# A change to a kernel

A Trainium2 kernel in raw Bass. Each change is traced through the code before it is run; then its result is given, and at the end why.

## The inputs

From the reference program:

~~~python
D_MODEL = 1024
BATCH = 1
SEQ = 512
DEPTH = 2
D_FF = 2816
DN_ALPHA = (2.0 * DEPTH) ** 0.25
DN_BETA = (8.0 * DEPTH) ** -0.25
LN_EPS = 1e-5
N_MOD = 9
RG_WIDTH = D_MODEL
RG_BLOCKS = 16
RG_BLOCK = RG_WIDTH // RG_BLOCKS
CONV_W = 4
RG_C = 8.0
GLA_HEADS = 4
GLA_DK = (D_MODEL // 2) // GLA_HEADS
GLA_DV = D_MODEL // GLA_HEADS
GLA_RANK = 16
GLA_TAU = 16.0
GLA_CHUNK = 64
EVEN_SPLITS = (RG_WIDTH, RG_WIDTH, GLA_HEADS * GLA_DK, GLA_HEADS * GLA_DK,
               GLA_HEADS * GLA_DV, GLA_HEADS * GLA_DV, GLA_RANK)
EVEN_OFFSETS = tuple(int(o) for o in np.cumsum(EVEN_SPLITS)[:-1])
EVEN_IN = sum(EVEN_SPLITS)
EVEN_MIX = RG_WIDTH + GLA_HEADS * GLA_DV
MLA_HEADS = 8
MLA_NOPE = 128
MLA_ROPE = 64
MLA_V = 128
MLA_Q_RANK = 256
MLA_KV_RANK = 128
MLA_QBLOCK = 128
ROPE_THETA = 10000.0
ODD_IN = MLA_Q_RANK + MLA_KV_RANK + MLA_ROPE
N_EVEN = (DEPTH + 1) // 2
N_ODD = DEPTH // 2
F32 = jnp.float32
GRID_W = 64
CTX_LEN = 256
HEAD_DIM = 64
D_CONV = 512
CONV_K = 31
def setup_inputs(seed=0):
    out = dict(first_inputs(seed))
    for name, value in second_inputs(seed + 1).items():
        if name != "x":
            out[name + "_2"] = value
    return out
def setup_inputs(seed=0):
    import zlib
    import numpy as np
    out = dict(_drawn_inputs(seed))
    spreads = {}
    factors = {'mod_b': 5.251,
     'conv_b': 7.623,
     'rg_ba': 8.0,
     'rg_bx': 8.0,
     'gla_wa2': 3.562,
     'gla_ba': 8.0,
     'gla_norm_g': 8.0,
     'q_norm_g': 8.0,
     'kv_norm_g': 8.0,
     'ctx_2': 4.102,
     'norm_g_2': 8.0,
     'b_ada_2': 5.991,
     'conv_b_2': 8.0,
     'cln_g_2': 8.0,
     'cln_b_2': 8.0,
     'na_q_norm_2': 8.0,
     'na_k_norm_2': 8.0,
     'na_rpb_2': 8.0,
     'wa_q_norm_2': 8.0,
     'wa_k_norm_2': 8.0,
     'wa_sink_2': 8.0}
    for name, (base, spread) in spreads.items():
        noise = np.random.default_rng([zlib.crc32(name.encode()), seed]).standard_normal(out[name].shape)
        drawn = base * np.exp(spread * noise) if base else spread * noise
        out[name] = jnp.asarray(drawn.astype(out[name].dtype))
    for name, factor in factors.items():
        out[name] = (out[name] * factor).astype(out[name].dtype)
    return out
~~~

## The kernel

This version passes the check below. Parts that the changes do not touch are left out, as marked.

~~~python
from contextlib import ExitStack
import numpy as np
import concourse.bass as bass
from concourse import mybir
F32 = mybir.dt.float32
F32R = mybir.dt.float32r
I32 = mybir.dt.int32
ALU = mybir.AluOpType
ACT = mybir.ActivationFunctionType
D = 1024
S = 512
NT = 8
LN_EPS = 1e-5
EPS = 1e-6
ALPHA = 4.0 ** 0.25
# ... lines 16 to 22 stand in the diff
    ("conv2_w", 248), ("conv2_b", 8), ("cln_g", 8), ("cln_b", 8), ("na_q", 2), ("na_k", 2), ("wa_q", 2),
    ("wa_k", 2), ("sink", 16), ("freq", 1),
]
CONST = [("ones", 128), ("bones", 128), ("rax", 128), ("ident", 128), ("rmla", 128), ("cmask", 512),
# ... lines 27 to 34 left out
CONST_AT, NCONST = places(CONST)
class Lin:
    def __init__(self, name, tensor, idx, mgs, kt, k0, mt, kch, split, low, toks):
        self.name, self.tensor, self.idx, self.mgs, self.kt, self.k0 = name, tensor, idx, list(mgs), kt, k0
# ... lines 39 to 42 left out
    def first(self, m):
        return self.slab0 + (m // self.mt) * len(self.cuts)
    def ahead(self, m):
        last, n = self.first(m) + len(self.cuts) - 1, self.first(m)
# ... lines 47 to 66 left out
        self.slot, self.before = None, None
# ... lines 68 to 98 left out
    for k0 in (0, 4):
# ... lines 100 to 204 left out
        assert key not in self.at, key
# ... lines 206 to 224 left out
def _build(nc, a, out, ctx):
    te, ve, se, ge, sy = nc.tensor, nc.vector, nc.scalar, nc.gpsimd, nc.sync
    ev = Events(nc, ctx)
    at, newest = ev.at, ev.newest
    def sig(*key):
        return ev.count_up(1, key)
    def dsig(*key):
        return ev.count_up(16, key)
    def prev(engine):
        return newest[engine]
    def close(engine, phase):
        at[(engine + "_end", phase)] = newest[engine]
    def sb(name, n, dt=F32):
        return ctx.enter_context(nc.sbuf_tensor(name, [128, n], dt))
    cols = sb("cols", NCOL)
    const = sb("const", NCONST)
    modc = sb("modc", 144)
# ... lines 242 to 248 stand in the diff
        base = o0 // 8 * 8
        key = (base, o1, dt == F32R)
        if key not in cuts:
            i = len(cuts)
            with ExitStack() as inner:
                if base:
                    inner.enter_context(nc.sbuf_tensor(f"before{i}", [128, base], F32))
                cuts[key] = inner.enter_context(nc.sbuf_tensor(f"cut{i}", [128, o1 - base], dt))
        return cuts[key][:, o0 - base:o1 - base]
    def ar(o0, o1):
        return cut(o0, o1, F32)
    def rr(o0, o1):
        return cut(o0, o1, F32R)
    PS = [ctx.enter_context(nc.psum_tensor(f"ps{i}", [128, 512], F32)) for i in range(8)]
    def col(name, i=0, n=1):
        return cols[:, COL_AT[name][0] + i:COL_AT[name][0] + i + n]
    def con(name, i=0, n=None):
        o, w = CONST_AT[name]
        return const[:, o + i:o + i + (w if n is None else n)]
    def region(off, nt, n):
        return ar(off, off + nt * n).rearrange("p (t n) -> p t n", n=n)
# ... lines 270 to 273 left out
    def epsc(v):
        return small[:, 0:1] if v == LN_EPS else small[:, 1:2]
    ones, ident, one_col = con("ones"), con("ident"), small[:, 2:3]
# ... lines 277 to 284 left out
    first = [ar(F0 + 2 * D * t, F0 + 2 * D * (t + 1)) for t in range(8)]
# ... lines 286 to 298 left out
    QT, KT, VT, LR = region(F0, 4, 512), region(F0 + 2048, 4, 512), region(F0 + 4096, 4, 1024), region(F0 + 8192, 4, 512)
# ... lines 300 to 307 left out
    CQ = region(F0, 4, 512)
    QN = region(F0 + 2048, NT, 512)
    QP = region(F0 + 6144, 4, 512)
    KN = region(F0 + 8192, NT, 512)
    VM = region(F0 + 12288, 4, 1024)
    posb = ar(F0 + 16384, F0 + 16896).bitcast(I32)
    UT = [ar(23040 + 512 * i, 23040 + 512 * (i + 1)) for i in range(16)]
# ... lines 315 to 322 left out
    AG = region(P0 + 4 * CPW, 4, 768)
    Y = region(P0, NT, 768)
    P1 = P0 + 6324
    NQ, NK, NV = region(P1, 4, 768), region(P1 + 3072, 4, 768), region(P1 + 6144, 6, 512)
# ... lines 327 to 341 stand in the diff
        return UH[:, k, g[0]:g[1]], UL[:, k, g[0]:g[1]]
# ... lines 343 to 380 left out
    def sp_linear(name):
        L = LIN[name]
# ... lines 383 to 412 left out
        for _ in range(n):
# ... lines 414 to 436 left out
    bank_until, turn, bank, kept = [None] * 8, [0], {}, set()
    def pe_take(until):
        while turn[0] % 8 in kept:
            turn[0] += 1
        b = turn[0] % 8
        turn[0] += 1
        if bank_until[b] is not None:
            te.wait_ge(*(yield bank_until[b]))
        bank_until[b] = until
        return b
    def pe_weights(n):
        te.wait_ge(*(yield low_of(n) if SLABS[n].lin.split else raw_of(n)))
    def pe_linear(name, x, groups, until, ready, after=None, beside=None):
        L = LIN[name]
# ... lines 451 to 477 left out
    def pe_linear_tok(name, x, until, ready, ncol=256, c0s=(0,)):
# ... lines 479 to 520 left out
    def nothing(m):
        return
        yield
    def pe_sum(parts, lhs, n, until, key):
        b = bank[key] = yield from pe_take(until)
        for i, (t, ready) in enumerate(parts):
# ... lines 527 to 544 left out
        for i, (v, key) in enumerate(((cb, "d_cb"), (cb2, "d_c2"), (cc, "d_cc"))):
# ... lines 546 to 561 left out
        se.activation(e, e, ACT.Exp, scale=-1.0).then_inc(*sig("a_lam", 1))
# ... lines 563 to 606 left out
        ve.scalar_tensor_tensor(out=q, in0=p, scalar=2.0, in1=q, op0=ALU.mult, op1=ALU.add).then_inc(*sig("v_lam", 7))
# ... lines 608 to 621 left out
        name, tile0, _ = [x for x in ffn_parts(l, f, half) if x[1] <= tile][-1]
# ... lines 623 to 809 left out
    def dve_ln(tag, h, m, last=4):
# ... lines 811 to 876 left out
        for k0 in (0, 4):
# ... lines 878 to 991 left out
        for k0 in (0, 4):
# ... lines 993 to 1023 left out
        for k0 in (0, 4):
# ... lines 1025 to 1171 left out
            ve.tensor_tensor_scan(bc, con("cmask"), LR[:, h, :], 0.0, ALU.mult, ALU.add).then_inc(*sig("v_bc", h))
# ... lines 1173 to 1245 left out
    def pe_rope(i, x, ready, n, r):
        b = bank["p_rp", i] = yield from pe_take(("v_rp0", i))
        te.wait_ge(*(yield ready))
# ... lines 1249 to 1260 left out
    def mla_jobs():
        out = []
        for h in range(8):
            r = slice(64 * (h % 2), 64 * (h % 2) + 64)
# ... lines 1265 to 1272 stand in the diff
        for name in ab("oi"):
            after = (lambda m: pe_ln(u, "B") if m == 0 else nothing(m)) if name[-1] == "A" else None
# ... lines 1275 to 1288 left out
    def act_odd():
# ... lines 1290 to 1305 left out
        for i in range(2):
            se.wait_ge(*(yield "p_cs", i))
            se.activation(TA[2 + i], PS[bank["p_cs", i]][:, :], ACT.Sqrt, bias=epsc(LN_EPS),
                          scale=D / (256, 128)[i]).then_inc(*sig("a_cstd", i))
# ... lines 1310 to 1370 left out
    def pool_odd():
# ... lines 1372 to 1374 left out
        for t in range(NT):
            ge.wait_ge(*(yield "a_oh", t))
            ge.tensor_tensor(UL[:, t, :], QN[:, t, :], UH[:, t, :].bitcast(F32), ALU.subtract).then_inc(*sig("g_ol", t))
        yield from pool_tail(("oo",), "o", (1, 2))
    def sp_odd():
        for name in ab("oi"):
            yield from sp_linear(name)
        sy.wait_ge(*(yield "v_x", "f10", 0))
# ... lines 1383 to 1418 stand in the diff
        for i in range(n + 3):
# ... lines 1420 to 1488 stand in the diff
    def act_ctx():
# ... lines 1490 to 1522 left out
    def act_mod(l, key, src, n, off, o):
# ... lines 1524 to 1527 left out
        for t in range(NT):
            se.wait_ge(*(yield "v_rn", key, t))
            se.activation(NH[:, t, off:off + n], t512[o + t % 2][:, 0:n], ACT.Identity, bias=adac[:, i + 24 * l + t:i + 24 * l + t + 1],
                          scale=ca[:, t:t + 1]).then_inc(*sig("a_nh", key, t))
# ... lines 1532 to 1536 left out
        ve.scalar_tensor_tensor(out=ca, in0=ad[:, 8:16], scalar=1.0, in1=col("norm_g", 8 * l, 8), op0=ALU.add,
                                op1=ALU.mult).then_inc(*sig("v_ca", key))
# ... lines 1539 to 1561 left out
    def nready(l, both):
        def ready(k, gi):
# ... lines 1564 to 1569 left out
    def pe_head_sums(key, groups, o):
        for gi, g in enumerate(groups):
            n = g[1] - g[0]
# ... lines 1573 to 1595 stand in the diff
            for gi, g in enumerate(groups):
                n = g[1] - g[0]
# ... lines 1598 to 1604 stand in the diff
                ve.wait_ge(*(yield "p_hb", key, t, gi))
                xt = x[:, t, g[0]:g[1]]
                ve.scalar_tensor_tensor(out=xt, in0=xt, scalar=gcol, in1=PS[bank["p_hb", key, t, gi]][:, 0:g[1] - g[0]],
# ... lines 1608 to 1611 left out
    def act_wk_norm(l, gi):
        n0, n1 = GR[gi]
        se.wait_ge(*(yield "p_hb", ("wq", l), 3, 0))
# ... lines 1615 to 1618 left out
        se.activation(t512[0][:, 0:n1 - n0], WK[:, 0, n0:n1], ACT.Square).then_inc(*sig("a_wsq", l, gi))
        se.wait_ge(*(yield "p_ws", l, gi))
        se.activation(t512[1][:, 0:n1 - n0], PS[bank["p_ws", l, gi]][:, 0:n1 - n0], ACT.Sqrt, bias=epsc(EPS),
                      scale=1.0 / 64).then_inc(*sig("a_wstd", l, gi))
# ... lines 1623 to 1628 left out
        ve.scalar_tensor_tensor(out=WK[:, 0, n0:n1], in0=WK[:, 0, n0:n1], scalar=gq[:, 3:4], in1=r, op0=ALU.mult,
                                op1=ALU.mult).then_inc(*sig("v_wn", l, gi))
# ... lines 1631 to 1640 left out
    def dve_taps(l, n, tiles_made=4):
        plan = taps_of(l)
        for _ in range(n):
            if taps_done[l] >= len(plan) or plan[taps_done[l]][0] >= tiles_made:
                return
            t, c0, w, h0, j0 = plan[taps_done[l]]
            taps_done[l] += 1
            o = AG[:, t, h0:h0 + w]
            for j in range(j0, min(j0 + 4, 31)):
                x, c = CP[:, t, c0 + j:c0 + j + w], col("conv2_w", 124 * l + 4 * j + t)
                if j == 0:
                    ve.wait_ge(*(yield "v_cp", l, t, 0))
                    ve.tensor_scalar(o, x, c, col("conv2_b", 4 * l + t), ALU.mult, ALU.add).then_inc(*sig("v_tap", l, t, h0, j))
                else:
                    ve.wait_ge(*prev("v"))
                    ve.scalar_tensor_tensor(out=o, in0=x, scalar=c, in1=o, op0=ALU.mult, op1=ALU.add).then_inc(*sig("v_tap", l, t, h0, j))
# ... lines 1657 to 1703 left out
    def dve_conv_norm(l):
        for c0, n, h0, g in spans(l):
# ... lines 1706 to 1710 left out
            ve.reciprocal(t512[2][:, 0:n], t512[2][:, 0:n]).then_inc(*sig("v_cr", l, h0))
            ve.wait_ge(*prev("v"))
            for t in range(4):
# ... lines 1714 to 1716 left out
                ve.tensor_tensor(o, o, t512[2][:, 0:n], ALU.mult).then_inc(*sig("v_cn2", l, h0, t))
    def act_branch(l, tag, groups, close_to):
        def epilogue(m):
            for gi, g in enumerate(groups):
# ... lines 1721 to 1725 left out
                se.activation(t512[i][:, 0:n], PS[bank[(tag, l), m, gi]][:, 0:n], ACT.Silu).then_inc(*sig("a_gate", tag, l, m, gi))
                se.wait_ge(*(yield "v_bp", tag, l, m, gi))
# ... lines 1728 to 1733 stand in the diff
                ve.wait_ge(*(yield "a_gate", tag, l, m, gi))
                tb = t512[i][:, 0:n]
# ... lines 1736 to 1761 left out
    def dve_merge(l, i, ms, groups):
        for m in ms:
# ... lines 1764 to 1775 left out
            yield from dve_linear(("merge", l, i, m), nothing)
            yield from dve_linear(("proj", l, i, m), epilogue)
    def pool_merge(l, i, ms):
# ... lines 1779 to 1818 stand in the diff
            yield from pe_rms(key, 512 if key[0] == "x" else 256, 0 if key[0] == "x" else 5)
# ... lines 1820 to 1825 left out
# ... lines 1826 to 1848 stand in the diff
        yield from pe_wk_norm(l, 1)
        yield from pe_merge(l, 1, [3], QG, ready)
        for t in range(4):
            yield from pe_rope((l, t), WQ[:, t, 0:512], ("v_hn", ("wq", l), t, 0), 512, con("rax"))
            yield from pe_merge(l, 1, [4 + t], QG, ready)
# ... lines 1854 to 1860 stand in the diff
        yield from pe_linear(("wo", l), nrhs, QG, lambda m, gi: ("v_out", l, m, gi), lambda k, gi: [(("v_yl", "g_yl2")[k % 2], l, k)])
    def act_second(l):
        QG, full = groups_of(l), l == 0
        nq = QG[-1][1]
        for key in sums_of(l):
            x = key[0] == "x"
            if l == 0:
                ready = lambda t: ("v_x", "f11", "B", t)
            else:
                ready = lambda t: ("v_out", 0, t, 0 if x else 1)
# ... lines 1871 to 1873 left out
        def glu(m):
            if m % 2:
                t = m // 2
                se.wait_ge(*(yield "p_mm", ("glu", l), m))
                for gi, (c0, n, h0, g) in enumerate(spans(l)):
                    if t >= 2:
                        se.wait_ge(*(yield "v_cp", l, t - 2, gi))
                    se.activation(t512[2 * gi + t % 2][:, 0:n], PS[bank[("glu", l), m, gi]][:, 0:n], ACT.Sigmoid).then_inc(*sig("a_glu", l, t, gi))
        def to(dst, name, kind, groups, fn=ACT.Copy):
# ... lines 1883 to 1888 left out
        def tok(name, dst, ncol, d0, kind):
            yield from act_slabs(LIN[name].ahead(0))
            for t in range(6):
                se.wait_ge(*(yield "p_mm", name, t, 0))
                se.activation(dst[:, t, d0:d0 + ncol], PS[bank[name, t, 0]][:, 0:ncol], ACT.Copy).then_inc(*sig(*kind, t))
# ... lines 1894 to 1896 left out
        yield from act_linear(("nk", l), to(NK, ("nk", l), "a_nk", GR))
        se.wait_ge(*(yield "v_cp", l, 3, len(QG) - 1))
# ... lines 1899 to 1907 stand in the diff
            se.wait_ge(*(yield "v_b0", l, t))
            se.activation(BH[:, t, 0:nq], BF[t % 2][:, 0:nq], ACT.Copy).then_inc(*sig("a_bh0", l, t))
# ... lines 1910 to 1913 left out
        yield from act_linear(("wq", l), to(WQ, ("wq", l), "a_wq", QG))
# ... lines 1915 to 1921 stand in the diff
        yield from act_wk_norm(l, 0)
# ... lines 1923 to 1929 stand in the diff
        se.wait_ge(*(yield "p_end", ("merged", l)))
        for m in range(NT):
            se.wait_ge(*(yield "v_y", l, 2, m, len(QG) - 1))
            se.activation(NH[:, m, 0:nq], Y[:, m, 0:nq], ACT.Copy).then_inc(*sig("a_yh2", l, m))
        yield from act_linear(("wo", l), nothing)
    def dve_second(l):
        QG, full = groups_of(l), l == 0
# ... lines 1937 to 1939 left out
        for i, nme in enumerate(("na_q", "na_k", "wa_q", "wa_k")):
            ve.tensor_scalar(gq[:, i:i + 1], col(nme, l), 0.125 if i % 2 == 0 else 1.0, None, ALU.mult).then_inc(*sig("v_gq", l, i))
# ... lines 1942 to 1965 left out
        yield from dve_linear(("nk", l), taps(3))
# ... lines 1967 to 1978 stand in the diff
# ... lines 1979 to 1992 left out
# ... lines 1993 to 1999 stand in the diff
# ... lines 2000 to 2004 left out
        for t in range(4):
            yield from dve_rope((l, t), WQ[:, t, 0:512], 512, con("cosx"), con("sinx"), t512[2], t512[3])
# ... lines 2007 to 2013 stand in the diff
# ... lines 2014 to 2024 left out
        QG = groups_of(l)
# ... lines 2026 to 2046 left out
    def sp_second(l):
        for name in (("glu", l), ("nq", l), ("nk", l), ("nv", l, 0), ("nv", l, 1)):
# ... lines 2049 to 2058 stand in the diff
            yield from sp_linear(("proj", l, 0, m))
        for name in (("ngate", l), ("wq", l), ("wk", l), ("wv", l)):
# ... lines 2061 to 2154 left out
def _consts():
# ... lines 2156 to 2180 left out
    out["sinx"][:] = np.sin(ang)
# ... lines 2182 to 2191 stand in the diff
    j = np.arange(64)[:, None]
# ... lines 2193 to 2234 left out
    kv = g["w_kv_up"][0].reshape(128, 8, 256)
# ... lines 2236 to 2281 left out
    build(nc, aps, out)
# ... lines 2283 to 2289 stand in the diff
    out = nc.dram_tensor("out_x", (D, S), F32, kind="ExternalOutput").ap()
# ... lines 2291 to 2294 left out
~~~

## The check

Each version is built for the chip and then run in the instruction-level simulator with its race detector on. The run must end, and the outputs must be finite and agree with the reference within bounds. A version can fail by a data race, a semaphore race, a deadlock, NaN or inf, wrong values, a read of memory that it has not written, or a refusal by the build. The simulator fills memory that was never written with NaN and refuses most reads of bytes that still belong to an earlier tile.

## Change 1, to the kernel above

~~~diff
--- before.py
+++ after.py
@@ -16,7 +16,7 @@
 NEG = -1e30
 NRAW = 3
 MRING = 3
-ARENA = 49000
+ARENA = 52800
 COLS = [
     ("mod_b", 144), ("ln_g", 48), ("ln_b", 48), ("conv_w", 32), ("conv_b", 8), ("rg_ba", 8), ("rg_bx", 8),
     ("rg_lam", 8), ("gla_ba", 4), ("gla_g", 2), ("q_g", 2), ("kv_g", 1), ("norm_g", 16), ("b_ada", 48),
@@ -242,7 +242,7 @@
     adac = sb("adac", 96)
     deriv = sb("deriv", 144)
     small = sb("small", 4)
-    st = sb("st", 16)
+    st = sb("st", 32)
     cuts = {}
     def cut(o0, o1, dt):
         assert o1 <= ARENA, (o0, o1)
@@ -327,15 +327,16 @@
     BH, BL = rregion(P1 + 3072, 4, 768)
     SG = region(P1 + 6144, 4, 768)
     Z0 = P1 + 9216
-    WQ, WK, WV = region(P1, 4, 768), region(Z0 + 4096, 1, 768), region(Z0 + 4864, 6, 128)
-    SBUFS = [ar(Z0 + 768 * i, Z0 + 768 * (i + 1)) for i in range(3)]
-    PBUFS = [ar(Z0 + 768 * i, Z0 + 768 * (i + 1)) for i in range(3, 5)]
-    tt_sb = ar(Z0 + 3840, Z0 + 5632)
-    assert Z0 + 5632 <= ARENA
-    t512 = [ar(Z0 + 512 * i, Z0 + 512 * (i + 1)) for i in range(11)]
+    SBUFS = [region(Z0 + 1536 * i, 2, 768) for i in range(3)]
+    PBUFS = [region(Z0 + 1536 * i, 2, 768) for i in range(3, 5)]
+    Z1 = Z0 + 7680
+    tt_sb = [ar(Z1, Z1 + 1792), ar(13312, 13312 + 1792)]
+    assert Z1 + 1792 <= ARENA
+    WQ, WK, WV = region(P1, 4, 768), region(Z1, 1, 768), region(Z1 + 768, 6, 128)
+    t512 = [ar(Z0 + 512 * i, Z0 + 512 * (i + 1)) for i in range(15)]
     BF = [ar(Z0 + 768 * i, Z0 + 768 * (i + 1)) for i in range(2)]
-    sel = [const[:, CONST_AT["rmla"][0] + 8 * t:CONST_AT["rmla"][0] + 8 * t + 8] for t in range(4)]
-    back = [const[0:8, CONST_AT["cmask"][0] + 128 * t:CONST_AT["cmask"][0] + 128 * t + 128] for t in range(4)]
+    sel = const[:, CONST_AT["rmla"][0]:CONST_AT["rmla"][0] + 32]
+    back = [const[32 * t:32 * t + 32, CONST_AT["cmask"][0]:CONST_AT["cmask"][0] + 128] for t in range(4)]
     gq = deriv[:, 96:100]
     GR = [(0, 512), (512, 768)]
     def urhs(k, g):
@@ -1265,8 +1266,8 @@
             for qb in range(4):
                 w, q = (qb + 1) * 128, slice(qb * 128, qb * 128 + 128)
                 out.append(dict(
-                    init=-3e38, scale=192.0 ** -0.5, sink=None, bufs=(UT[8:12], UT[12:14]), rows=(0, 128), out=QN[:, h, q],
-                    scores=[(w, [(QN[:, h, q], KN[:, h, 0:w]), (QP[r, h // 2, q], CQ[r, 3, 0:w])], con("causal", 512 - w, w), None)],
+                    scale=192.0 ** -0.5, bufs=(UT[8:12], UT[12:14]), out=QN[:, h, q],
+                    scores=(w, [(QN[:, h, q], KN[:, h, 0:w]), (QP[r, h // 2, q], CQ[r, 3, 0:w])], con("causal", 512 - w, w)),
                     v=[VM[:, k, h * 128:(h + 1) * 128] for k in range(qb + 1)]))
         return out
     def pe_odd(u):
@@ -1383,36 +1384,30 @@
         sy.dma_start(posb, a["positions"].to_broadcast([128, S])).then_inc(*dsig("d_pos"))
         for name in [("qn",), ("qp",), ("kn",), ("vu",)] + ab("oo"):
             yield from sp_linear(name)
-    def chunks(J):
-        n = sum(w for w, _, _, _ in J["scores"]) // 128
-        return [(b0, min(n, b0 + 4)) for b0 in range(0, n, 4)]
     def pe_attention(tag, jobs):
         n = len(jobs)
         for i in range(n + 3):
             if i < n:
-                for gi, (w, pairs, _, _) in enumerate(jobs[i]["scores"]):
-                    b = bank["p_s", tag, i, gi] = yield from pe_take(("v_max", tag, i, gi))
-                    for k, (lh, rh) in enumerate(pairs):
-                        ins = te.matmul(PS[b][:, 0:w], lh, rh, start=k == 0, stop=k == len(pairs) - 1)
-                    ins.then_inc(*sig("p_s", tag, i, gi))
+                w, pairs, _ = jobs[i]["scores"]
+                b = bank["p_s", tag, i] = yield from pe_take(("v_max", tag, i))
+                for k, (lh, rh) in enumerate(pairs):
+                    ins = te.matmul(PS[b][:, 0:w], lh, rh, start=k == 0, stop=k == len(pairs) - 1)
+                ins.then_inc(*sig("p_s", tag, i))
             if 0 <= i - 2 < n:
                 J = jobs[i - 2]
                 sbuf = J["bufs"][0][(i - 2) % len(J["bufs"][0])]
                 te.wait_ge(*(yield "v_p", tag, i - 2))
-                for ci, (b0, b1) in enumerate(chunks(J)):
-                    b = bank["p_t", tag, i - 2, ci] = yield from pe_take((("a_pt", "v_pt")[ci], tag, i - 2))
-                    for k in range(b0, b1):
-                        ins = te.transpose(PS[b][:, (k - b0) * 128:(k - b0 + 1) * 128], sbuf[:, k * 128:(k + 1) * 128], ident)
-                    ins.then_inc(*sig("p_t", tag, i - 2, ci))
+                b = bank["p_t", tag, i - 2] = yield from pe_take(("a_pt", tag, i - 2))
+                for k in range(J["scores"][0] // 128):
+                    ins = te.transpose(PS[b][:, k * 128:(k + 1) * 128], sbuf[:, k * 128:(k + 1) * 128], ident)
+                ins.then_inc(*sig("p_t", tag, i - 2))
             if 0 <= i - 3 < n:
                 J = jobs[i - 3]
                 pbuf = J["bufs"][1][(i - 3) % len(J["bufs"][1])]
                 b = bank["p_pv", tag, i - 3] = yield from pe_take(("a_av", tag, i - 3))
-                for ci in range(len(chunks(J))):
-                    te.wait_ge(*(yield ("a_pt", "v_pt")[ci], tag, i - 3))
-                p0, p1 = J["rows"]
+                te.wait_ge(*(yield "a_pt", tag, i - 3))
                 for k, vk in enumerate(J["v"]):
-                    ins = te.matmul(PS[b][p0:p1, 0:128], vk, pbuf[:, k * 128:(k + 1) * 128], start=k == 0, stop=k == len(J["v"]) - 1)
+                    ins = te.matmul(PS[b][:, 0:128], vk, pbuf[:, k * 128:(k + 1) * 128], start=k == 0, stop=k == len(J["v"]) - 1)
                 ins.then_inc(*sig("p_pv", tag, i - 3))
     def act_attention(tag, jobs):
         n = len(jobs)
@@ -1420,69 +1415,152 @@
             if i < n:
                 J = jobs[i]
                 sbuf = J["bufs"][0][i % len(J["bufs"][0])]
-                at_, nm, sm, es = sum(x[0] for x in J["scores"]), *[st[:, 4 * (i % 4) + k:4 * (i % 4) + k + 1] for k in (1, 2, 3)]
+                w, nm, sm = J["scores"][0], *[st[:, 4 * (i % 4) + k:4 * (i % 4) + k + 1] for k in (1, 2)]
                 se.wait_ge(*(yield "v_nmax", tag, i))
-                se.activation(sbuf[:, 0:at_], sbuf[:, 0:at_], ACT.Exp, bias=nm, accum_out=sm).then_inc(*sig("a_exp", tag, i))
-                if J["sink"] is not None:
-                    se.activation(es, J["sink"], ACT.Exp, bias=nm).then_inc(*sig("a_sink", tag, i))
+                se.activation(sbuf[:, 0:w], sbuf[:, 0:w], ACT.Exp, bias=nm, accum_out=sm).then_inc(*sig("a_exp", tag, i))
             if 0 <= i - 2 < n:
                 J = jobs[i - 2]
-                pbuf = J["bufs"][1][(i - 2) % len(J["bufs"][1])]
-                b0, b1 = chunks(J)[0]
-                se.wait_ge(*(yield "p_t", tag, i - 2, 0))
+                pbuf, w = J["bufs"][1][(i - 2) % len(J["bufs"][1])], J["scores"][0]
+                se.wait_ge(*(yield "p_t", tag, i - 2))
                 if i - 2 >= len(J["bufs"][1]):
                     se.wait_ge(*(yield "p_pv", tag, i - 2 - len(J["bufs"][1])))
-                se.activation(pbuf[:, 0:b1 * 128], PS[bank["p_t", tag, i - 2, 0]][:, 0:b1 * 128], ACT.Copy).then_inc(*sig("a_pt", tag, i - 2))
+                se.activation(pbuf[:, 0:w], PS[bank["p_t", tag, i - 2]][:, 0:w], ACT.Copy).then_inc(*sig("a_pt", tag, i - 2))
             if 0 <= i - 3 < n:
-                J = jobs[i - 3]
-                p0, p1 = J["rows"]
                 se.wait_ge(*(yield "p_pv", tag, i - 3))
-                se.activation(J["out"], PS[bank["p_pv", tag, i - 3]][p0:p1, 0:128], ACT.Copy).then_inc(*sig("a_av", tag, i - 3))
-    def dve_attention(tag, jobs, between=lambda i: nothing(i)):
+                se.activation(jobs[i - 3]["out"], PS[bank["p_pv", tag, i - 3]][:, 0:128], ACT.Copy).then_inc(*sig("a_av", tag, i - 3))
+    def dve_attention(tag, jobs):
         n = len(jobs)
-        for i in range(n + 3):
+        for i in range(n + 2):
             if i < n:
                 J = jobs[i]
                 ns = len(J["bufs"][0])
                 sbuf = J["bufs"][0][i % ns]
                 mx, nm = [st[:, 4 * (i % 4) + k:4 * (i % 4) + k + 1] for k in (0, 1)]
                 if i >= ns:
-                    ve.wait_ge(*(yield "p_t", tag, i - ns, len(chunks(jobs[i - ns])) - 1))
-                first_, o = J["init"], 0
-                for gi, (w, _, mask, ready) in enumerate(J["scores"]):
-                    ve.wait_ge(*(yield "p_s", tag, i, gi))
-                    if ready is not None:
-                        ve.wait_ge(*(yield ready))
-                    if gi:
-                        ve.wait_ge(*prev("v"))
-                    ve.tensor_tensor_reduce(sbuf[:, o:o + w], PS[bank["p_s", tag, i, gi]][:, 0:w], mask, J["scale"], first_,
-                                            ALU.add, ALU.max, mx).then_inc(*sig("v_max", tag, i, gi))
-                    first_, o = mx, o + w
+                    ve.wait_ge(*(yield "p_t", tag, i - ns))
+                w, _, mask = J["scores"]
+                ve.wait_ge(*(yield "p_s", tag, i))
+                ve.tensor_tensor_reduce(sbuf[:, 0:w], PS[bank["p_s", tag, i]][:, 0:w], mask, J["scale"], -3e38,
+                                        ALU.add, ALU.max, mx).then_inc(*sig("v_max", tag, i))
                 ve.wait_ge(*prev("v"))
                 if i >= 4:
-                    ve.wait_ge(*(yield "a_exp" if jobs[i - 4]["sink"] is None else "a_sink", tag, i - 4))
+                    ve.wait_ge(*(yield "a_exp", tag, i - 4))
                 ve.tensor_scalar(nm, mx, -1.0, None, ALU.mult).then_inc(*sig("v_nmax", tag, i))
             if 0 <= i - 1 < n:
                 J = jobs[i - 1]
-                sbuf = J["bufs"][0][(i - 1) % len(J["bufs"][0])]
-                o, sm, es = sum(x[0] for x in J["scores"]), *[st[:, 4 * ((i - 1) % 4) + k:4 * ((i - 1) % 4) + k + 1] for k in (2, 3)]
-                if J["sink"] is not None:
-                    ve.wait_ge(*(yield "a_sink", tag, i - 1))
-                    ve.tensor_tensor(sm, sm, es, ALU.add).then_inc(*sig("v_sum", tag, i - 1))
+                sbuf, w = J["bufs"][0][(i - 1) % len(J["bufs"][0])], J["scores"][0]
+                sm = st[:, 4 * ((i - 1) % 4) + 2:4 * ((i - 1) % 4) + 3]
+                ve.wait_ge(*(yield "a_exp", tag, i - 1))
+                ve.reciprocal(sm, sm).then_inc(*sig("v_rsum", tag, i - 1))
+                ve.wait_ge(*prev("v"))
+                ve.tensor_scalar(sbuf[:, 0:w], sbuf[:, 0:w], sm, None, ALU.mult).then_inc(*sig("v_p", tag, i - 1))
+    def stat(i, k, s=None):
+        o = 8 * (i % 4) + 2 * k
+        return st[:, o:o + 2] if s is None else st[:, o + s:o + s + 1]
+    def pe_pairs(tag, jobs):
+        n = len(jobs)
+        for i in range(n + 3):
+            if i < n:
+                J, w = jobs[i], jobs[i]["w"]
+                for s in range(2 if w else 0):
+                    b = bank["p_s", tag, i, s] = yield from pe_take(("v_max", tag, i, s))
+                    te.matmul(PS[b][:, 0:w], J["q"][s], J["k"][s], start=True, stop=True).then_inc(*sig("p_s", tag, i, s))
+                for s in range(2):
+                    b = bank["p_sx", tag, i, s] = yield from pe_take(("v_max", tag, i, 2 + s))
+                    te.matmul(PS[b][:, 0:256], J["q"][s], J["kx"][s], start=True, stop=True).then_inc(*sig("p_sx", tag, i, s))
+            if 0 <= i - 2 < n:
+                w, sbuf = jobs[i - 2]["w"], SBUFS[(i - 2) % 3]
+                for s in range(2 if w else 0):
+                    te.wait_ge(*(yield "a_exp", tag, i - 2, s))
+                    b = bank["p_t", tag, i - 2, s] = yield from pe_take(("a_pt", tag, i - 2, s))
+                    for k in range(0, w, 128):
+                        ins = te.transpose(PS[b][:, k:k + 128], sbuf[:, s, k:k + 128], ident)
+                    ins.then_inc(*sig("p_t", tag, i - 2, s))
+                b = bank["p_tx", tag, i - 2] = yield from pe_take(("v_pt", tag, i - 2))
+                for s in range(2):
+                    te.wait_ge(*(yield "a_exp", tag, i - 2, s))
+                    for k in range(0, 256, 128):
+                        ins = te.transpose(PS[b][:, 256 * s + k:256 * s + k + 128], sbuf[:, s, w + k:w + k + 128], ident)
+                ins.then_inc(*sig("p_tx", tag, i - 2))
+            if 0 <= i - 3 < n:
+                J, w, pbuf = jobs[i - 3], jobs[i - 3]["w"], PBUFS[(i - 3) % 2]
+                b = bank["p_pv", tag, i - 3] = yield from pe_take(("v_o", tag, i - 3))
+                te.wait_ge(*(yield "v_rsum", tag, i - 3))
+                for s in range(2):
+                    te.matmul(PS[b][64 * s:64 * s + 64, 128:256], stat(i - 3, 2, s).to_broadcast([128, 64]), ident, start=True, stop=True)
+                for s in range(2 if w else 0):
+                    te.wait_ge(*(yield "a_pt", tag, i - 3, s))
+                te.wait_ge(*(yield "v_pt", tag, i - 3))
+                nv = len(J["v"][0])
+                for k in range(nv):
+                    for s in range(2):
+                        ins = te.matmul(PS[b][64 * s:64 * s + 64, 0:128], J["v"][s][k], pbuf[:, s, k * 128:(k + 1) * 128],
+                                        start=k == 0, stop=k == nv - 1)
+                ins.then_inc(*sig("p_pv", tag, i - 3))
+    def act_pairs(tag, jobs):
+        n = len(jobs)
+        for i in range(n + 3):
+            if i < n:
+                J, sbuf = jobs[i], SBUFS[i % 3]
+                se.wait_ge(*(yield "v_nmax", tag, i))
+                for s in range(2):
+                    x = sbuf[:, s, 0:J["w"] + 256]
+                    se.activation(x, x, ACT.Exp, bias=stat(i, 1, s), accum_out=stat(i, 2, s)).then_inc(*sig("a_exp", tag, i, s))
+                for s in range(2 if J["sink"] else 0):
+                    se.activation(stat(i, 3, s), J["sink"][s], ACT.Exp, bias=stat(i, 1, s)).then_inc(*sig("a_sink", tag, i, s))
+            if 0 <= i - 2 < n:
+                w, pbuf = jobs[i - 2]["w"], PBUFS[(i - 2) % 2]
+                for s in range(2 if w else 0):
+                    se.wait_ge(*(yield "p_t", tag, i - 2, s))
+                    if i >= 4:
+                        se.wait_ge(*(yield "p_pv", tag, i - 4))
+                    se.activation(pbuf[:, s, 0:w], PS[bank["p_t", tag, i - 2, s]][:, 0:w], ACT.Copy).then_inc(*sig("a_pt", tag, i - 2, s))
+            if 0 <= i - 3 < n:
+                se.wait_ge(*(yield "p_pv", tag, i - 3))
+                se.activation(jobs[i - 3]["out"], PS[bank["p_pv", tag, i - 3]][:, 0:128], ACT.Copy).then_inc(*sig("a_av", tag, i - 3))
+    def dve_pairs(tag, jobs, between=lambda i: nothing(i)):
+        n = len(jobs)
+        for i in range(n + 3):
+            if i < n:
+                J, w, sbuf = jobs[i], jobs[i]["w"], SBUFS[i % 3]
+                if i >= 3:
+                    ve.wait_ge(*(yield "p_tx", tag, i - 3))
+                for s in range(2 if w else 0):
+                    ve.wait_ge(*(yield "p_s", tag, i, s))
+                    if J["table"]:
+                        ve.wait_ge(*(yield J["table"][s]))
+                    ve.tensor_tensor_reduce(sbuf[:, s, 0:w], PS[bank["p_s", tag, i, s]][:, 0:w], J["mask"][s], 1.0, J["first"][s],
+                                            ALU.add, ALU.max, stat(i, 0, s)).then_inc(*sig("v_max", tag, i, s))
+                for s in range(2):
+                    ve.wait_ge(*(yield "p_sx", tag, i, s))
+                    if w:
+                        ve.wait_ge(*(yield "v_max", tag, i, s))
+                    ve.tensor_tensor_reduce(sbuf[:, s, w:w + 256], PS[bank["p_sx", tag, i, s]][:, 0:256], con("causal", 0, 256),
+                                            1.0, stat(i, 0, s) if w else J["first"][s], ALU.add, ALU.max,
+                                            stat(i, 0, s)).then_inc(*sig("v_max", tag, i, 2 + s))
+                ve.wait_ge(*prev("v"))
+                if i >= 4:
+                    ve.wait_ge(*((yield "a_sink", tag, i - 4, 1) if jobs[i - 4]["sink"] else (yield "a_exp", tag, i - 4, 1)))
+                ve.tensor_scalar(stat(i, 1), stat(i, 0), -1.0, None, ALU.mult).then_inc(*sig("v_nmax", tag, i))
+            if 0 <= i - 1 < n:
+                sm = stat(i - 1, 2)
+                if jobs[i - 1]["sink"]:
+                    ve.wait_ge(*(yield "a_sink", tag, i - 1, 1))
+                    ve.tensor_tensor(sm, sm, stat(i - 1, 3), ALU.add).then_inc(*sig("v_sum", tag, i - 1))
                     ve.wait_ge(*prev("v"))
                 else:
-                    ve.wait_ge(*(yield "a_exp", tag, i - 1))
+                    ve.wait_ge(*(yield "a_exp", tag, i - 1, 1))
                 ve.reciprocal(sm, sm).then_inc(*sig("v_rsum", tag, i - 1))
-                ve.wait_ge(*prev("v"))
-                ve.tensor_scalar(sbuf[:, 0:o], sbuf[:, 0:o], sm, None, ALU.mult).then_inc(*sig("v_p", tag, i - 1))
-            if 0 <= i - 2 < n and len(chunks(jobs[i - 2])) > 1:
-                J = jobs[i - 2]
-                pbuf = J["bufs"][1][(i - 2) % len(J["bufs"][1])]
-                b0, b1 = chunks(J)[1]
-                ve.wait_ge(*(yield "p_t", tag, i - 2, 1))
-                if i - 2 >= len(J["bufs"][1]):
-                    ve.wait_ge(*(yield "p_pv", tag, i - 2 - len(J["bufs"][1])))
-                ve.tensor_copy(pbuf[:, b0 * 128:b1 * 128], PS[bank["p_t", tag, i - 2, 1]][:, 0:(b1 - b0) * 128]).then_inc(*sig("v_pt", tag, i - 2))
+            if 0 <= i - 2 < n:
+                w, pbuf = jobs[i - 2]["w"], PBUFS[(i - 2) % 2]
+                ve.wait_ge(*(yield "p_tx", tag, i - 2))
+                if i >= 4:
+                    ve.wait_ge(*(yield "p_pv", tag, i - 4))
+                ve.tensor_copy(pbuf[:, :, w:w + 256], PS[bank["p_tx", tag, i - 2]][:, :].rearrange("p (a n) -> p a n", a=2)).then_inc(*sig("v_pt", tag, i - 2))
+            if 0 <= i - 3 < n:
+                o = jobs[i - 3]["out"]
+                ve.wait_ge(*(yield "a_av", tag, i - 3))
+                ve.tensor_tensor(o, o, PS[bank["p_pv", tag, i - 3]][:, 128:256], ALU.mult).then_inc(*sig("v_o", tag, i - 3))
             yield from between(i)
     def pe_ctx():
         yield from pe_rms(("cx", 0), 256, 5)
@@ -1573,23 +1651,21 @@
             b = bank["p_hs", key, gi] = yield from pe_take(("a_hstd", key, gi))
             for t in range(4):
                 te.wait_ge(*(yield "a_hsq", key, gi, t))
-                te.matmul(PS[b][0:8, 0:n], sel[t], t512[o + t % 2][:, 0:n], start=t == 0, stop=t == 3).then_inc(*sig("p_hs", key, gi, t))
+                te.matmul(PS[b][32 * t:32 * t + 32, 0:n], sel, t512[o + t][:, 0:n], start=True, stop=True).then_inc(*sig("p_hs", key, gi, t))
     def act_head_sums(key, x, groups, o):
         for gi, g in enumerate(groups):
             n = g[1] - g[0]
             for t in range(4):
-                if t >= 2:
-                    se.wait_ge(*(yield "p_hs", key, gi, t - 2))
-                elif gi:
-                    se.wait_ge(*(yield "p_hs", key, gi - 1, 3))
-                se.activation(t512[o + t % 2][:, 0:n], x[:, t, g[0]:g[1]], ACT.Square).then_inc(*sig("a_hsq", key, gi, t))
+                if gi:
+                    se.wait_ge(*(yield "p_hs", key, gi - 1, t))
+                se.activation(t512[o + t][:, 0:n], x[:, t, g[0]:g[1]], ACT.Square).then_inc(*sig("a_hsq", key, gi, t))
             se.wait_ge(*(yield "p_hs", key, gi, 3))
-            se.activation(t512[o + 2 + gi][0:8, 0:n], PS[bank["p_hs", key, gi]][0:8, 0:n], ACT.Sqrt, bias=epsc(EPS)[0:8],
+            se.activation(t512[o + 4 + gi][:, 0:n], PS[bank["p_hs", key, gi]][:, 0:n], ACT.Sqrt, bias=epsc(EPS),
                           scale=1.0 / 64).then_inc(*sig("a_hstd", key, gi))
     def dve_head_sums(key, groups, o):
         for gi, g in enumerate(groups):
             ve.wait_ge(*(yield "a_hstd", key, gi))
-            r = t512[o + 2 + gi][0:8, 0:g[1] - g[0]]
+            r = t512[o + 4 + gi][:, 0:g[1] - g[0]]
             ve.reciprocal(r, r).then_inc(*sig("v_hr", key, gi))
     def pe_head_scale(key, groups, o):
         for t in range(4):
@@ -1598,7 +1674,7 @@
                 b = bank["p_hb", key, t, gi] = yield from pe_take(("v_hn", key, t, gi))
                 if t == 0:
                     te.wait_ge(*(yield "v_hr", key, gi))
-                te.matmul(PS[b][:, 0:n], back[t], t512[o + 2 + gi][0:8, 0:n], start=True, stop=True).then_inc(*sig("p_hb", key, t, gi))
+                te.matmul(PS[b][:, 0:n], back[t], t512[o + 4 + gi][32 * t:32 * t + 32, 0:n], start=True, stop=True).then_inc(*sig("p_hb", key, t, gi))
     def dve_head_scale(key, x, groups, gcol):
         for t in range(4):
             for gi, g in enumerate(groups):
@@ -1728,6 +1804,7 @@
                 se.activation(BH[:, m, g[0]:g[1]], t512[i][:, 0:n], ACT.Copy).then_inc(*sig("a_bh", tag, l, m, gi))
         yield from act_linear((tag, l), epilogue)
     def dve_branch(l, tag, src, groups):
+        ve.wait_ge(*prev("v"))
         def epilogue(m):
             for gi, g in enumerate(groups):
                 n, i = g[1] - g[0], 2 * gi + m % 2
@@ -1779,40 +1856,37 @@
         for m in ms:
             yield from pool_linear(("merge", l, i, m), nothing)
             yield from pool_linear(("proj", l, i, m), nothing)
-    def ctx_scores(q, k):
-        return (256, [(q, k)], con("causal", 0, 256), None)
+    HEADS = (slice(0, 64), slice(64, 128))
+    def table_at(l, t):
+        return tt_sb[t % 2 if l else 0]
     def na_jobs(l):
         out = []
-        for h in range(8):
-            r = slice(64 * (h % 2), 64 * (h % 2) + 64)
-            vh = [NV[:, k, h * 64:(h + 1) * 64] for k in range(6)]
-            kc = NK[r, h // 2, 512:768]
+        for t in range(4):
+            vh = [[NV[:, k, (2 * t + s) * 64:(2 * t + s + 1) * 64] for k in range(6)] for s in range(2)]
             for qb in range(6 if l == 0 else 4):
-                q = NQ[r, h // 2, qb * 128:(qb + 1) * 128]
-                a0 = 896 * (h % 2) + (6 - 2 * qb) * 64
-                window = [(512, [(q, NK[r, h // 2, 0:512])], tt_sb[:, a0:a0 + 512], (f"d_tt{h % 2}", l, h))]
-                out.append(dict(init=-3e38, scale=1.0, sink=None, bufs=(SBUFS, PBUFS), rows=(r.start, r.stop), out=q,
-                                scores=(window if qb < 4 else []) + [ctx_scores(q, kc)], v=vh if qb < 4 else vh[4:6]))
+                q = slice(qb * 128, (qb + 1) * 128)
+                a0 = (6 - 2 * qb) * 64
+                out.append(dict(w=512 if qb < 4 else 0, q=[NQ[r, t, q] for r in HEADS], k=[NK[r, t, 0:512] for r in HEADS],
+                                kx=[NK[r, t, 512:768] for r in HEADS], first=(-3e38, -3e38), sink=None,
+                                mask=[table_at(l, t)[:, 896 * s + a0:896 * s + a0 + 512] for s in range(2)] if qb < 4 else None,
+                                table=[(f"d_tt{s}{t % 2}", l, t) for s in range(2)] if qb == 0 else None,
+                                v=vh if qb < 4 else [x[4:6] for x in vh], out=NQ[:, t, q]))
         return out
     def wa_jobs(l):
         out = []
-        for i in range(8):
-            h, kv = (i // 2) + 4 * (i % 2), i % 2
-            r = slice(64 * kv, 64 * kv + 64)
-            sk, kc = col("sink", 8 * l + h), WK[r, 0, 512:768]
-            vh = [WV[:, k, kv * 64:(kv + 1) * 64] for k in range(6)]
+        for t in range(4):
+            sk = [col("sink", 8 * l + t + 4 * s) for s in range(2)]
+            vh = [[WV[:, k, s * 64:(s + 1) * 64] for k in range(6)] for s in range(2)]
             for qb in range(6 if l == 0 else 4):
-                q = WQ[r, i // 2, qb * 128:(qb + 1) * 128]
-                k0, k1 = max(0, qb - 1), min(4, qb + 2)
-                m0, w = 128 * (k0 - qb + 1), (k1 - k0) * 128
-                window = [(w, [(q, WK[r, 0, k0 * 128:k1 * 128])], con("wmask", m0, w), None)] if qb < 4 else []
-                out.append(dict(init=sk, scale=1.0, sink=sk, bufs=(SBUFS, PBUFS), rows=(r.start, r.stop), out=q,
-                                scores=window + [ctx_scores(q, kc)], v=(vh[k0:k1] if qb < 4 else []) + vh[4:6]))
+                q = slice(qb * 128, (qb + 1) * 128)
+                k0, k1 = (max(0, qb - 1), min(4, qb + 2)) if qb < 4 else (0, 0)
+                w, m0 = (k1 - k0) * 128, 128 * (k0 - qb + 1)
+                out.append(dict(w=w, q=[WQ[r, t, q] for r in HEADS], k=[WK[r, 0, k0 * 128:k1 * 128] for r in HEADS],
+                                kx=[WK[r, 0, 512:768] for r in HEADS], first=sk, sink=sk, mask=[con("wmask", m0, w)] * 2 if w else None,
+                                table=None, v=[x[k0:k1] + x[4:6] for x in vh], out=WQ[:, t, q]))
         return out
     def groups_of(l):
         return GR if l == 0 else GR[:1]
-    def nax(l):
-        return (6 if l == 0 else 4) * 8 - 1
     def pe_second(l):
         QG, full = groups_of(l), l == 0
         for key in sums_of(l):
@@ -1826,23 +1900,23 @@
         yield from pe_head_sums(("nq", l), QG, 0)
         yield from pe_linear_tok(("nv", l, 0), nlhs, lambda t, c0: ("a_nv", l, 0, t), none)
         yield from pe_head_scale(("nq", l), QG, 0)
-        yield from pe_head_sums(("nk", l), GR, 4)
+        yield from pe_head_sums(("nk", l), GR, 6)
         yield from pe_linear_tok(("nv", l, 1), nlhs, lambda t, c0: ("a_nv", l, 1, t), none)
-        yield from pe_head_scale(("nk", l), GR, 4)
+        yield from pe_head_scale(("nk", l), GR, 6)
         te.wait_ge(*(yield "v_hn", ("nk", l), 3, 1))
         te.wait_ge(*(yield "a_nv", l, 1, 5))
-        yield from pe_attention(("na", l), na_jobs(l))
+        yield from pe_pairs(("na", l), na_jobs(l))
         yield from pe_linear(("agate", l), nrhs, QG, lambda m, gi: ("a_ag", l, m, gi), none)
         yield from pe_conv_norm(l)
         yield from pe_merge(l, 0, range(NT), QG, lambda k, gi: [(("v_bl0", "g_bl0")[k % 2], l, k)])
         yield from pe_linear(("ngate", l), nrhs, QG, lambda m, gi: ("a_gate", "ngate", l, m, gi), none)
         yield from pe_linear(("wq", l), nrhs, QG, lambda m, gi: ("a_wq", l, m, gi), none)
         yield from pe_linear(("wk", l), nrhs, GR, lambda m, gi: ("a_wk", l, gi), none)
-        yield from pe_head_sums(("wq", l), QG, 0)
+        yield from pe_head_sums(("wq", l), QG, 8)
         yield from pe_linear_tok(("wv", l), nlhs, lambda t, c0: ("a_wv", l, t), none, 128)
         ready = lambda k, gi: [("g_bl", "ngate", l, k, gi)]
         yield from pe_merge(l, 1, [0], QG, ready)
-        yield from pe_head_scale(("wq", l), QG, 0)
+        yield from pe_head_scale(("wq", l), QG, 8)
         yield from pe_merge(l, 1, [1], QG, ready)
         yield from pe_wk_norm(l, 0)
         yield from pe_merge(l, 1, [2], QG, ready)
@@ -1854,7 +1928,7 @@
         yield from pe_rope((l, 4), WK[:, 0, 0:512], ("v_wn", l, 0), 512, con("rax"))
         te.wait_ge(*(yield "v_rp", (l, 4)))
         te.wait_ge(*(yield "a_wv", l, 5))
-        yield from pe_attention(("wa", l), wa_jobs(l))
+        yield from pe_pairs(("wa", l), wa_jobs(l))
         yield from pe_linear(("wgate", l), nrhs, QG, lambda m, gi: ("a_gate", "wgate", l, m, gi), none)
         yield from pe_merge(l, 2, range(NT), QG, lambda k, gi: [("g_bl", "wgate", l, k, gi)])
         close("p", ("merged", l))
@@ -1899,9 +1973,9 @@
         se.wait_ge(*prev("a"))
         yield from act_head_sums(("nq", l), NQ, QG, 0)
         yield from tok(("nv", l, 0), NV, 256, 0, ("a_nv", l, 0))
-        yield from act_head_sums(("nk", l), NK, GR, 4)
+        yield from act_head_sums(("nk", l), NK, GR, 6)
         yield from tok(("nv", l, 1), NV, 256, 256, ("a_nv", l, 1))
-        yield from act_attention(("na", l), na_jobs(l))
+        yield from act_pairs(("na", l), na_jobs(l))
         yield from act_linear(("agate", l), to(SG, ("agate", l), "a_ag", QG, ACT.Silu))
         yield from act_conv_norm(l)
         for t in range(4):
@@ -1915,7 +1989,7 @@
         yield from act_linear(("wk", l), to(WK, ("wk", l), "a_wk", GR))
         se.wait_ge(*(yield "g_bl", "ngate", l, 3, len(QG) - 1))
         se.wait_ge(*prev("a"))
-        yield from act_head_sums(("wq", l), WQ, QG, 0)
+        yield from act_head_sums(("wq", l), WQ, QG, 8)
         yield from tok(("wv", l), WV, 128, 0, ("a_wv", l))
         yield from act_merge(l, 1, [0], QG)
         yield from act_merge(l, 1, [1], QG)
@@ -1923,7 +1997,7 @@
         yield from act_merge(l, 1, [2], QG)
         yield from act_wk_norm(l, 1)
         yield from act_merge(l, 1, range(3, 8), QG)
-        yield from act_attention(("wa", l), wa_jobs(l))
+        yield from act_pairs(("wa", l), wa_jobs(l))
         se.wait_ge(*(yield "p_mm", ("proj", l, 1, 7), 0))
         yield from act_branch(l, "wgate", QG, None)
         yield from act_merge(l, 2, range(NT), QG)
@@ -1967,12 +2041,12 @@
         yield from dve_head_sums(("nq", l), QG, 0)
         yield from tok(("nv", l, 0))
         yield from dve_head_scale(("nq", l), NQ, QG, gq[:, 0:1])
-        yield from dve_head_sums(("nk", l), GR, 4)
+        yield from dve_head_sums(("nk", l), GR, 6)
         yield from tok(("nv", l, 1))
         yield from dve_head_scale(("nk", l), NK, GR, gq[:, 1:2])
         close("v", ("heads", l))
         ve.wait_ge(*(yield "p_hb", ("nk", l), 3, 1))
-        yield from dve_attention(("na", l), na_jobs(l), lambda i: dve_taps(l, 1))
+        yield from dve_pairs(("na", l), na_jobs(l), lambda i: dve_taps(l, 2))
         yield from dve_taps(l, 99)
         yield from dve_linear(("agate", l), nothing)
         yield from dve_conv_norm(l)
@@ -1993,7 +2067,7 @@
         yield from dve_branch(l, "ngate", NQ, QG)
         yield from dve_linear(("wq", l), nothing)
         yield from dve_linear(("wk", l), nothing)
-        yield from dve_head_sums(("wq", l), QG, 0)
+        yield from dve_head_sums(("wq", l), QG, 8)
         yield from low_slabs("v", ve, LIN["wv", l].ahead(0))
         yield from dve_merge(l, 1, [0], QG)
         yield from dve_head_scale(("wq", l), WQ, QG, gq[:, 2:3])
@@ -2007,7 +2081,7 @@
             yield from dve_merge(l, 1, [4 + t], QG)
         yield from dve_rope((l, 4), WK[:, 0, 0:512], 512, con("cosx"), con("sinx"), t512[2], t512[3])
         ve.wait_ge(*(yield "p_mm", ("proj", l, 1, 7), 0))
-        yield from dve_attention(("wa", l), wa_jobs(l))
+        yield from dve_pairs(("wa", l), wa_jobs(l))
         yield from dve_branch(l, "wgate", WQ, QG)
         yield from dve_merge(l, 2, range(NT), QG)
         for m in range(0, NT, 2):
@@ -2049,10 +2123,12 @@
             yield from sp_linear(name)
         sy.wait_ge(*(yield "v_end", ("heads", l)))
         sy.wait_ge(*(yield "p_hb", ("nk", l), 3, 1))
-        for h in range(8):
-            if h >= 2:
-                sy.wait_ge(*(yield "v_max", ("na", l), (6 if l == 0 else 4) * (h - 2) + 3, 0))
-            sy.dma_start(tt_sb[:, 896 * (h % 2):896 * (h % 2 + 1)], a["rpb"][l, h]).then_inc(*dsig(f"d_tt{h % 2}", l, h))
+        for t in range(4):
+            last, per = t - (2 if l else 1), 4 if l else 6
+            for s in range(2):
+                if last >= 0:
+                    sy.wait_ge(*(yield "v_max", ("na", l), per * last + 3, s))
+                sy.dma_start(table_at(l, t)[:, 896 * s:896 * (s + 1)], a["rpb"][l, 2 * t + s]).then_inc(*dsig(f"d_tt{s}{t % 2}", l, t))
         yield from sp_linear(("agate", l))
         for m in range(NT):
             yield from sp_linear(("merge", l, 0, m))
@@ -2182,10 +2258,9 @@
     return np.concatenate([out[n] for n, _ in CONST], 1)
 def _sel():
     out = np.zeros((128, 640), np.float32)
-    for t in range(4):
-        for i in range(2):
-            out[64 * i:64 * i + 64, 8 * t + 2 * t + i] = 1.0
-            out[2 * t + i, 128 + 128 * t + 64 * i:128 + 128 * t + 64 * i + 64] = 1.0
+    for i in range(2):
+        out[64 * i:64 * i + 64, i] = 1.0
+        out[i::32, 128 + 64 * i:128 + 64 * i + 64] = 1.0
     return out
 def _rpb(r):
     L = r.shape[0]
@@ -2283,7 +2358,7 @@
 def kernel(**inputs):
     import concourse.bacc as _bacc
     from concourse.bass_utils import run_bass_kernel_spmd as _run
-    nc = _bacc.Bacc("TRN2", target_bir_lowering=False, num_devices=1)
+    nc = _bacc.Bacc("TRN2", target_bir_lowering=False, num_devices=1, dynamic_dma_scratch_size=1024)
     arrays = {f"in_{k}": np.ascontiguousarray(v) for k, v in layout(inputs).items()}
     aps = {k[3:]: nc.dram_tensor(k, v.shape, mybir.dt.from_np(v.dtype), kind="ExternalInput").ap()
            for k, v in arrays.items()}
~~~

### Trace

**Step 1. Hunks in order.**
- `ARENA` goes from 49000 to 52800 floats, and `st` from 16 to 32 columns.
- `SBUFS`/`PBUFS` become 2x768 pairs at Z0. `tt_sb` becomes a two-entry list at Z1 = Z0+7680 and 13312. `WK`/`WV` move to Z1, `t512` grows to 15 entries, and `sel`/`back` take new shapes.
- `mla_jobs`, `pe_attention`, `act_attention` and `dve_attention` are simplified to one score group.
- New `stat`, `pe_pairs`, `act_pairs` and `dve_pairs` treat two heads per job and normalise after PV.
- Head sums: one 32-row group per t, offsets 0, 6 and 8, std in `t512[o + 4 + gi]`.
- `dve_branch` gains a wait. `na_jobs`/`wa_jobs` are rewritten; `nax` and `ctx_scores` go.
- Table DMAs use `d_tt{s}{t%2}`. `_sel` is rewritten. `dynamic_dma_scratch_size=1024` is added.

**Step 2. Space.** Growth is 3800·4 + 16·4 = 15264 bytes per partition. The Trainium skill's SBUF page gives a 16 KiB DMA scratch carveout; from 16384 down to 1024 frees 15360. The new total therefore has 96 bytes more room than the passing one, if the argument is that carveout in bytes. The assert `Z1 + 1792 <= ARENA` needs Z0 ≤ 43328, where the old one needed 43368. P0 is in left-out lines, so that 40-float window cannot be closed.

**Step 3. Is 13312..15104 free?** Only l=1 and odd t use it. The owner is defined in left-out lines; its size suits the context residual, which layer 1 no longer updates, but no printed line says so. The DMA follows `v_end` of heads l and `p_hb`, so earlier work on the normalised input is behind it.

**Step 4. Table DMAs.** l=0: t=0 has last=-1, no wait. t=1 waits `v_max` job 3, s; t=3 waits job 15. Jobs 6t..6t+3 use the table, so 6·2+3=15 is right. l=1: t=2 waits job 3 and t=3 waits job 7, two buffers. DVE waits `J["table"][s]` at qb 0 under the same key. a0 runs 384, 256, 128, 0, and 896+384+512=1792 stays inside. At t=1, l=0, jobs 4 and 5 need no table, so DVE reaches job 6 and the DMA can arrive.

**Step 5. t512 overlaps.** nq uses 0..3 and 4,5; nk 6..9 and 10,11; wq 8..11 and 12,13; all below 15. `WK` starts exactly at t512's end, and `WV` ends at Z1+1536. For gi=1 each square waits `p_hs key, gi-1, t`. `SBUFS` at na start cover t512[0..8]; DVE waits `p_hb nk 3 1` first. `PBUFS` cover t512[9..14]; ACT's first write waits `p_t` and DVE's waits `p_tx`, both behind the PE reads in PE order. WK/WV are evacuated after `p_mm`, which follows `pe_pairs` on the PE, so table reads have ended.

**Step 6. Head sums' values and legality.** `sel` is [128,32], output partitions 32t..32t+31, one bank. Different column tiles may share a bank with disjoint partitions, by the PSUM page. Each start clears only its own quadrant. Columns 2..31 of `sel` are zero, so those rows become sqrt(eps), finite after reciprocal, and meet zero rows of `back`. `out[i::32, 128+64*i:...]` sets rows 32t+i, so `back[t]` spreads row i to its 64 partitions. K=32 at row 32t, including 96, is a permitted start; each (t, gi) takes its own bank, so row tiles do not share one.

**Step 7. PV bank.** Does the broadcast matmul lose its result to the following start? Column range 128:256 is written first with start; then k=0 on 0:128 starts in the same quadrants. That clears bits, not data, and nothing accumulates on 128:256 afterwards. Heads s=0 and s=1 lie in different quadrants, so interleaving k is sound. The product gives out[m,n] = r[n], the right scale per query column. ACT reads 0:128, then DVE waits `a_av` before reading 128:256, so the two never collide. The bank is held until `v_o`.

**Step 8. `st` slots.** `stat` reaches 8·3+6+1=31, inside 32. `a_exp(i)` overwrites the sum of job i-4, read by PE at its iteration i-1. `a_exp(i)` follows `v_nmax(i)`, which follows `p_sx(i)`, issued later on the PE; matmuls complete in order. `v_nmax(i)` overwrites the bias only after `a_sink`/`a_exp` of i-4, s=1. The second reduce waits `v_max i, s` before taking `stat(i,0,s)`, and the negation waits `prev("v")`.

**Step 9. Buffer reuse and progress.** First trips: i=0 scores; i=2 transposes job 0; i=3 PV job 0. At i=3 DVE waits `p_tx` 0 from PE iteration 2, then reuses SBUFS[0]. At i=4 both pbuf writers wait `p_pv` 0 before job 2 reuses PBUFS[0]. A full middle trip takes eight banks (4 scores, 2 p_t, p_tx, p_pv), so p_s(i) waits `v_max(i-1)`, and p_pv(i-3) waits `v_o(i-4)`; each release belongs to iteration i-1 of ACT or DVE and needs PE iteration i-1 at most. Trips with w=0 take fewer banks and look further back. The last trip, i=n+2, does PV, `a_av` and `v_o` only. No cycle appears.

**Step 10. Jobs.** Head t+4s sits in WQ half s, as the old `(i//2)+4*(i%2)` did; sinks match. pbuf order is window then context, and `x[k0:k1] + x[4:6]` agrees. At qb 4 and 5, `k0,k1=(0,0)` builds an empty slice `WK[r, 0, 0:0]` that is never issued, since `range(2 if w else 0)` skips it. Whether slicing alone is refused is not shown.

**Step 11. In-place output and readers.** `a_av(i)` overwrites NQ[:,t,q] only after both heads' scores of that job. `dve_branch` reads WQ after its new wait on `v_o`. NQ's `v_o` is far earlier on DVE, and the same new wait covers it.

**Step 12. MLA and removed names.** w ≤ 512 makes one chunk, so `a_pt` copies everything; slots 0..2 of `st` agree on both engines. `nax` has no printed use; an unseen use would be a name error, but none is shown.

**Step 13. Weighing.** No printed line gives a race, cycle or wrong value. Residual risk lies in the build: the tight arena assert, the empty slice, the step-0 stationary operand. The riskiest new access is the PE read of `stat(i - 3, 2, s)`, closed by `te.wait_ge(*(yield "v_rsum", tag, i - 3))` and, for its reuse, by DVE's wait on `p_sx`. The forecast is a pass.

Verdict before the run: it passes the check (chance of passing: 75 in 100).

### Result

The version passed the check. It also gave the right result on a Trainium2 chip.

## Why change 1 passed

A near version failed with a semaphore race:

~~~text
SemaphoreRace: DVE (I-33979) waits for semaphore $189 d_tt0 >= 80, which can be met by SP (I-33955) (incremented it to 80) and also by SP (I-33957) (incremented it to 96): on hardware the wait may pass after either.
~~~

From that version to this one:

~~~diff
--- before.py
+++ after.py
@@ -1870,5 +1870,5 @@
                                 kx=[NK[r, t, 512:768] for r in HEADS], first=(-3e38, -3e38), sink=None,
                                 mask=[table_at(l, t)[:, 896 * s + a0:896 * s + a0 + 512] for s in range(2)] if qb < 4 else None,
-                                table=[(f"d_tt{s}", l, t) for s in range(2)] if qb == 0 else None,
+                                table=[(f"d_tt{s}{t % 2}", l, t) for s in range(2)] if qb == 0 else None,
                                 v=vh if qb < 4 else [x[4:6] for x in vh], out=NQ[:, t, q]))
         return out
@@ -2129,5 +2129,5 @@
                 if last >= 0:
                     sy.wait_ge(*(yield "v_max", ("na", l), per * last + 3, s))
-                sy.dma_start(table_at(l, t)[:, 896 * s:896 * (s + 1)], a["rpb"][l, 2 * t + s]).then_inc(*dsig(f"d_tt{s}", l, t))
+                sy.dma_start(table_at(l, t)[:, 896 * s:896 * (s + 1)], a["rpb"][l, 2 * t + s]).then_inc(*dsig(f"d_tt{s}{t % 2}", l, t))
         yield from sp_linear(("agate", l))
         for m in range(NT):
~~~

The easiest place to break was the table semaphore in layer 1. There `table_at` alternates two buffers and `last = t - 2`, so for t=0 and t=1 the guard `if last >= 0:` skips the wait and both DMAs for one `s` can be in flight.

In the near version both raise `d_tt0`. Layer 0 contributes 4·16 = 64, t=0 makes 80 and t=1 makes 96. DVE's wait for 80 can then be met by either SP DMA, exactly the pair in the message. The DMA page gives the rule: two in-flight DMAs sharing a semaphore can fill each other's count, so use one semaphore per in-flight slot.

Here `f"d_tt{s}{t % 2}"`, written alike in `na_jobs` and `sp_second`, gives each buffer half its own semaphore. After layer 0 each stands at 32; layer 1 takes it to 48 and then 64. The second increment, for t=2 or t=3, waits for `v_max` of job 3 or 7, which DVE issues after its own table wait at job 0 or 4. Layer 0 was safe even with one semaphore per `s`, because t=1 to 3 wait for job 3, 9 or 15.

The trace in hindsight. The forecast was right. The deciding place was step 4: it recounted the job waits correctly and saw "two buffers" and "the same key", but never asked whether the two ungated layer 1 DMAs shared a semaphore, the fault the near version shows. The naming that prevents it went untested. Steps 2 and 3 rested on left-out lines (P0, the owner of 13312); step 12 likewise rested on no unseen use of `nax`. The pass settles that the arena assert holds, that the empty slice in step 10 and the step-0 stationary operand build, and that no checked conflict arises at 13312; the right chip result is separate evidence.

To carry over. When a change gives a DMA target a second buffer, check that loads which can now be in flight together and are waited for separately raise different semaphores, and that each semaphore's next increment is ordered after the consumer's previous wait or after the increments which that wait counted.
